# A change to a kernel

A Trainium2 kernel in raw Bass. Each change is traced through the code before it is run; then its result is given, and at the end why.

## The inputs

From the reference program:

~~~python
D_MODEL = 1024
BATCH = 1
SEQ = 256
DEPTH = 2
N_MIXERS = 2
N_RET = (DEPTH + 1) // 2
N_LRU = DEPTH // 2
RET_HEADS = D_MODEL // 256
RET_DK = 256
RET_DV = 2 * RET_DK
RET_QK_W = RET_HEADS * RET_DK
RET_V_W = RET_HEADS * RET_DV
RET_CHUNK = 128
ROPE_BASE = 10000.0
LRU_WIDTH = 1536
LRU_BLOCK = 256
LRU_BLOCKS = LRU_WIDTH // LRU_BLOCK
LRU_CONV = 4
LRU_C = 8.0
D_FF = ((8 * D_MODEL // 3 + 255) // 256) * 256
NORM_EPS = 1e-6
DEPTH_2 = 1
GRID_W = 64
CTX_LEN = 256
D_SSD = D_MODEL
SSD_HEADDIM = 64
SSD_HEADS = D_SSD // SSD_HEADDIM
SSD_GROUPS = 4
SSD_HEADS_PER_GROUP = SSD_HEADS // SSD_GROUPS
SSD_STATE = 128
CONV_W = 5
CHUNK = 128
CONV_DIM = D_SSD + 2 * SSD_GROUPS * SSD_STATE
D_FOURIER = D_MODEL // 2
FOURIER_GROUPS = 4
FOURIER_CH = D_FOURIER // FOURIER_GROUPS
D_MIX = D_SSD + D_FOURIER
D_PROJ = D_SSD + CONV_DIM + 2 * SSD_HEADS + D_FOURIER
N_EXPERT_GROUPS = 4
EXPERTS_PER_GROUP = 8
N_EXPERTS = N_EXPERT_GROUPS * EXPERTS_PER_GROUP
TOP_K_INNER = 2
def setup_inputs(seed=0):
    out = dict(first_inputs(seed))
    for name, value in second_inputs(seed + 1).items():
        if name != "x":
            out[name + "_2"] = value
    return out
def setup_inputs(seed=0):
    import zlib
    import numpy as np
    out = dict(_drawn_inputs(seed))
    spreads = {}
    factors = {'lru_gate_b': 14.461,
     'ctx_2': 4.232,
     'norm1_2': 2.885,
     'conv_b_2': 8.0,
     'd_skip_2': 200.0,
     'ssd_norm_2': 3.546,
     'b_rg_2': 21.957,
     'b_re_2': 18.345,
     'norm2_2': 3.251}
    for name, (base, spread) in spreads.items():
        noise = np.random.default_rng([zlib.crc32(name.encode()), seed]).standard_normal(out[name].shape)
        drawn = base * np.exp(spread * noise) if base else spread * noise
        out[name] = jnp.asarray(drawn.astype(out[name].dtype))
    for name, factor in factors.items():
        out[name] = (out[name] * factor).astype(out[name].dtype)
    return out
~~~

## The kernel

This version passes the check below. Parts that the changes do not touch are left out, as marked.

~~~python
from contextlib import ExitStack
import numpy as np
import concourse.bass as bass
from concourse import mybir
F32 = mybir.dt.float32
F32R = mybir.dt.float32r
I32 = mybir.dt.int32
ALU = mybir.AluOpType
ACT = mybir.ActivationFunctionType
AX_X = mybir.AxisListType.X
P = 128
T = 256
D = 1024
KD = D // P
EPS = 1e-6
HEADS, DK, DV = 4, 256, 512
# ... lines 17 to 23 left out
SH, SP_, SG_, SN = 16, 64, 4, 128
KX, KB = D // P, SG_ * SN // P
# ... lines 26 to 29 left out
NG, NJ, FE = 4, 8, 512
NE = NG * NJ
KE = FE // P
CAP = 64
UNIT = 4096
BPU = UNIT // P
BPC = 8
CHUNK = BPC * P
SPLIT = 3
RING = 6
# ... lines 40 to 64 left out
SLOT = [u % DENSE_SLOTS for u in range(DENSE)]
TURN = [SLOT[:u].count(SLOT[u]) for u in range(DENSE)]
DENSE_USES = [SLOT.count(i) for i in range(RING)]
# ... lines 68 to 71 left out
                          ("ret_out", KV * KD), ("ffn_in0", 2 * KF * KD), ("ffn_out0", KF * KD), ("lru_u", KL * KD),
                          ("lru_y", KL * KD), ("ffn_in1", 2 * KF * KD), ("ffn_out1", KF * KD)):
    CHUNK_AT[_name] = _n, _blocks_of // BPC
    _n += _blocks_of // BPC
CHUNKS = _n
OUTER = ("ret_g", "ffn_in0", "lru_u", "ffn_in1")
# ... lines 78 to 84 stand in the diff
_tiles("g", 8)
_tiles("v", 8)
_tiles("q", 4)
_tiles("k", 4)
def _mod(*units):
# ... lines 90 to 141 left out
_tiles("t_tok", 4)
_tiles("route", 2)
for _n, _item in enumerate(_seq):
    TILE[_item] = _n
def two_blocks(nc, a, out):
    ctx = ExitStack()
    with ctx:
# ... lines 149 to 152 left out
        def over(of, off, name, *dims):
            return nc.alloc_sbuf_tensor_at(name, [P, *dims], F32R, offset=base[of] + 4 * off)
        def sem(name):
            return ctx.enter_context(nc.semaphore(name))
        ps = ctx.enter_context(nc.psum_tensor("ps", [P, 8, 512], F32))
        base = {}
        ring = [sb(f"ring{s}", [P, UNIT]) for s in range(RING)]
        X = sb("X", [P, KD, T])
        ones = sb("ones", [P, P])
        ident = sb("ident", [P, P])
        upper = sb("upper", [P, P])
        iota = sb("iota", [P, CAP])
# ... lines 165 to 172 left out
        small = sb("small", [P, 640])
# ... lines 174 to 176 left out
        HM = sb("HM", [P, 2 * KD, T])
        SQ = sb("SQ", [P, KD, T])
        work = sb("work", [P, 13888])
        H, M = HM[:, 0:KD, :], HM[:, KD:2 * KD, :]
        flat_hm = HM[:, :, :].rearrange("p a b -> p (a b)")
        flat_sq = SQ[:, :, :].rearrange("p a b -> p (a b)")
        flat_cst = cst[:, :]
        def cut(v, *dims):
            if len(dims) == 1:
                return v
            if len(dims) == 2:
                return v.rearrange("p (a b) -> p a b", b=dims[1])
            return v.rearrange("p (a b c) -> p a b c", b=dims[1], c=dims[2])
        def at(off, *dims, of=None):
            return cut((work if of is None else of)[:, off:off + int(np.prod(dims))], *dims)
# ... lines 192 to 215 left out
        la = at(0, KL, T)
        lr_tail = at(12324, KL - KD, T)
        sp8, nsp8 = small[:, 96:96 + KL], small[:, 108:108 + KL]
        lsp = at(120, 3, KL, of=small)
        def r_tiles(i, n=1):
            return M[:, i:i + n, :] if i < KD else lr_tail[:, i - KD:i - KD + n, :]
        hcat = cut(flat_hm, KD, 2 * T)
        pad3 = at(0, 3, 2, T + 2 * CPAD)
        conv2 = at(1024, 2, 2, T, of=flat_sq)
        wctx = act2[:, :, 0:T]
        ctxT = at(1560, KD, T)
        xs_lat, b_lat, c_lat = at(1560, KX, T), at(3608, KB, T), at(4632, KB, T)
        xs_tok, b_tok = at(5656, 4, D), at(9752, 2, KB * P)
        mix = at(10776, KX + FG, T)
        h0 = at(0, SG_, 512, of=flat_sq)
        dtx, dta, dtb, dtc = (flat_sq[0:ND, 512 * i:512 * i + 512] for i in range(4))
        scr = flat_cst[0:ND, 2048:2560]
        wfour = at(2048, FG, P, of=flat_cst)
        elog, sneg, stot = small[0:ND, 161:162], small[0:ND, 160:161], small[0:ND, 162:163]
        tok6 = at(256, 6, ND, of=small)
        nega = at(448, 2, ND, of=small)
        xw = cut(flat_hm, 4, D)
        rmask, decm = at(0, 2, 2, 384, of=flat_hm), at(1536, 2, 2, 384, of=flat_hm)
        ce = at(3072, 2, 512, of=flat_hm)
        cbx = at(0, 2, 384)
        ccs = cst[:, 0:256]
# ... lines 242 to 258 stand in the diff
        slot_used = [sem(f"slot_used{i}") for i in range(RING)]
        bank_full = [sem(f"bank_full{i}") for i in range(ROT)]
        bank_read = [sem(f"bank_read{i}") for i in range(ROT)]
        s = {n: sem(n) for n in (
            "ld_vec", "rtok_full", "rtok_ready", "g_ready", "gate_hi", "gate_lo",  "ld_glob", "ld_ret", "ld_ssd", "ld_ctx", "ld_wdt", "ld_wfour", "ld_route",
            "ones_set", "csil_zero", "csil_ready", "w_hi_ready", "w_lo_ready", "chunk_used", "in_hi_ready", "in_lo_ready",
            "sq_ready", "osq_ready", "sum_ready", "silu_ready", "hid_ready", "gy_ready", "pool_ready", "pool_step", "stats_full", "rstd_ready", "scaled_ready", "h_ready", "x_ready", "rope_done",
            "on_ready", "omv_ready", "osd_ready", "pads_zero", "uc_ready", "lsp_dve", "lsp_act", "a_ready",
            "th_ready", "lsq_arg", "lsq_ready", "go_ready", "mod_full", "mod_ready", "conv_ready", "wt_ready",
# ... lines 268 to 274 stand in the diff
            if t >= ROT:
                pe.wait_ge(bank_read[t % ROT], t // ROT)
        def await_full(eng, t):
            eng.wait_ge(bank_full[t % ROT], t // ROT + 1)
        def await_read(eng, t):
            eng.wait_ge(bank_read[t % ROT], t // ROT + 1)
        def chunks_by(name, j):
            first, count = CHUNK_AT[name]
            if name == "ret_v":
                return first + 4 * (j + 1) + 2
            if name == "ret_out" or name.startswith("ffn_out"):
                return min(first + -(-2 * (j + 1) * (KV if name == "ret_out" else KF) // BPC) + 2, CHUNKS)
            if name in OUTER and j < 4:
                return first + 10 + j // 2
            upto = first + 2 * (j + 1) + 2
            return min(upto, first + count) if name == "lru_y" else upto
        def await_unit(eng, u):
            if u:
                eng.wait_ge(slot_full[SLOT[u]], 16 * (TURN[u] + (SLOT[u] != 0)))
# ... lines 294 to 300 left out
        def await_norm(eng, n):
            kind, i = NORMS[n]
            if kind == "ffn":
                await_read(eng, TILE[f"ffn_in{i}", KF - 1])
# ... lines 305 to 312 left out
        def _(sp):
            sp.dma_start(vec[:, :], a["vec"]).then_inc(s["ld_vec"], 16)
            for j, piece in enumerate(("x", "w", "x", "w", "x", "x", "w", "w")):
# ... lines 316 to 318 left out
                else:
                    n = (None, 0, None, 1, None, None, 2, 3)[j]
                    part = slice(n * CHUNK, (n + 1) * CHUNK)
                    sp.dma_start(ring[0][:, part], a["dense"][0][:, part]).then_inc(first_in[n], 16)
            for u in range(1, DENSE):
                if TURN[u]:
                    sp.wait_ge(slot_used[SLOT[u]], TURN[u])
                sp.dma_start(ring[SLOT[u]][:, :], a["dense"][u]).then_inc(slot_full[SLOT[u]], 16)
            def load_expert(n, unit):
                i = EXPERT_SLOT[n]
                sp.dma_start(ring[i][:, :], a["experts"][bass.ds(unit, 1)].rearrange("u p n -> (u p) n")).then_inc(
                    slot_full[i], 16)
            def expert_rest(done):
                with sp.Fori(0, EXPERT_UNITS // RING - 1) as b:
                    for n in range(RING):
                        early = 2 if n >= RING - 2 else 1
                        sp.wait_ge(slot_used[EXPERT_SLOT[n]], b + done + (DENSE_USES[EXPERT_SLOT[n]] + early))
                        load_expert(n, b * RING + n + RING)
            sp.wait_ge(s["chunk_used"], CHUNKS)
            for n in range(RING):
                if EXPERT_SLOT[n] != PART_SLOT:
                    sp.wait_ge(slot_used[EXPERT_SLOT[n]], DENSE_USES[EXPERT_SLOT[n]])
# ... lines 341 to 343 left out
            n_rounds = sp.value_load(rounds[0:1, 0:1], min_val=1, max_val=T // CAP)
            with sp.If(n_rounds > 1):
                with sp.Fori(1, n_rounds) as r:
                    for n in range(RING):
                        early = 1 if n >= RING - 2 else 0
                        sp.wait_ge(slot_used[EXPERT_SLOT[n]], r * (EXPERT_UNITS // RING) + (DENSE_USES[EXPERT_SLOT[n]] + early))
# ... lines 350 to 352 left out
            sp.dma_start(out, H).then_inc(s["out_done"], 16)
            sp.wait_ge(s["out_done"], 16)
        @block.gpsimd
        def _(pool):
# ... lines 357 to 359 left out
            pool.dma_start(iota[:, :], a["glob"][:, 0:CAP]).then_inc(s["ld_glob"], 16)
            pool.dma_start(ident[:, :], a["glob"][:, CAP:CAP + P]).then_inc(s["ld_glob"], 16)
            pool.dma_start(upper[:, :], a["glob"][:, CAP + P:CAP + 2 * P]).then_inc(s["ld_glob"], 16)
            pool.dma_start(wdt[:, :, :], a["wdt"]).then_inc(s["ld_wdt"], 16)
            steps = [0]
            def settle(x):
                x.then_inc(s["pool_step"], 1)
                steps[0] += 1
                pool.wait_ge(s["pool_step"], steps[0])
# ... lines 369 to 380 left out
            for j in range(KL):
                await_read(pool, TILE["lru_u", j] if j < KL // 2 else TILE["lru_y", j - KL // 2])
# ... lines 383 to 385 left out
            await_read(pool, TILE["ffn_out1", 3])
# ... lines 387 to 393 left out
        def _(pe):
# ... lines 395 to 401 left out
            def mm(o, l, r, start, stop, inc=None):
                i = pe.matmul(o, l, r, start=start, stop=stop)
                if left:
                    assert inc is None
                    i.then_inc(left.pop(), 1)
                elif inc is not None:
                    i.then_inc(inc, 1)
# ... lines 409 to 482 left out
            def mod_cols(i):
                await_read(pe, TILE["mod", i])
# ... lines 485 to 550 left out
            def values(h):
                await_read(pe, TILE[f"s{h}", 0])
                await_read(pe, TILE["v", 2 * h + 1])
# ... lines 554 to 559 left out
            def turn_head(h):
                for tau in range(2):
                    t = TILE[f"t{h}", tau]
                    await_room(pe, t)
                    await_read(pe, TILE[f"o{h}", tau])
# ... lines 565 to 656 left out
            await_read(pe, TILE["turn", KX + KB - 1])
            await_read(pe, TILE["turn", KX + KB - 2])
# ... lines 659 to 667 left out
            for kind, i in head_order():
# ... lines 669 to 681 left out
                else:
# ... lines 683 to 685 left out
                    if i == 0:
                        await_read(pe, TILE["state", 2])
                        await_read(pe, TILE["state", 3])
# ... lines 689 to 691 left out
                    dm, par = decm[:, i % 2], i % 2
                    state_of = h0[:, i // 4, :]
                    lo = (i % 4) * SP_
# ... lines 695 to 701 left out
            def fourier(g):
                t = TILE["dft", 3 * g]
                await_room(pe, t)
                if g == 0:
                    await_read(pe, TILE["ssd_f", 1])
# ... lines 707 to 711 left out
                await_read(pe, t)
                for n, (tau, part, tab) in enumerate(((0, 0, clx), (1, 0, clx), (0, 1, slx), (1, 1, slx))):
                    lo = tau * 256 + part * P
# ... lines 715 to 717 left out
                await_read(pe, t + 1)
# ... lines 719 to 723 left out
            gemm("mix_out", "mix_out", KD, KX + FG, lambda c: mix[:, c, :],
                 lambda c: pe.wait_ge(s["h_ready"], KD * 2 + c + 1) if c < KX else await_read(pe, TILE["dft", 3 * (c - KX) + 2]))
# ... lines 726 to 730 left out
            for tau in range(2):
                for half in range(2):
                    tt = TILE["t_tok", 2 * tau + half]
                    await_room(pe, tt)
                    turned(tt, [H[:, 4 * half + c, tau * P:(tau + 1) * P] for c in range(4)])
            await_room(pe, t)
            for tau in range(2):
                for c in range(KD):
                    mm(bank(t)[:, tau * 64:tau * 64 + NG + NE], H[:, c, tau * P:(tau + 1) * P], wroute[:, c, :],
                       c == 0, c == KD - 1, bank_full[t % ROT] if tau == 1 and c == KD - 1 else None)
            t = TILE["route", 1]
            await_room(pe, t)
            pe.wait_ge(s["msk_ready"], 1)
            mm(bank(t)[:, 0:NE], upper[:, :], msk[:, 0, :], True, True)
            mm(bank(t)[:, NE:2 * NE], ones[:, :], msk[:, 0, :], True, False)
# ... lines 746 to 753 stand in the diff
            def scatter(use0, n0, par):
                for part in range(4):
# ... lines 756 to 805 stand in the diff
                                for e in range(2):
                                    lo = c * D + half * 512
# ... lines 808 to 813 stand in the diff
        @block.scalar
        def _(act):
            steps = [0]
            def fn(o, i, f, inc=None, **kw):
                x = act.activation(o, i, f, **kw)
                if inc is not None:
                    x.then_inc(inc, 1)
                return x
            def settle(x):
                x.then_inc(s["act_step"], 1)
                steps[0] += 1
                act.wait_ge(s["act_step"], steps[0])
            def read(t, o, f=ACT.Copy, cols=512, **kw):
                await_full(act, t)
                fn(o, bank(t)[:, 0:cols], f, bank_read[t % ROT], **kw)
# ... lines 829 to 844 left out
            def next_input(i, name, units):
                first = CHUNK_AT[name][0]
# ... lines 847 to 868 left out
            def mixer_out(name, before=None):
                for j in range(4):
# ... lines 871 to 873 left out
                    await_full(act, t)
# ... lines 875 to 879 left out
            def weights_hi(upto):
                for n in range(chunk[0], upto):
                    u, lo = CHUNK_UNIT[n]
# ... lines 883 to 899 left out
            for j in range(8):
                weights_hi(chunks_by("ret_g", j))
                await_read(act, TILE["g", j])
# ... lines 903 to 918 left out
            def gate_hi(h):
                for tau in range(2):
                    await_read(act, TILE[f"t{h}", tau])
                    part = slice(tau * P, (tau + 1) * P)
# ... lines 923 to 932 left out
            def ffn(layer):
                for j in range(KF // 2):
                    weights_hi(chunks_by(f"ffn_in{layer}", 2 * j))
                    await_read(act, TILE[f"ffn_in{layer}", 2 * j])
# ... lines 937 to 941 left out
            for j in range(KL // 2):
                t = TILE["lru_u", j]
                weights_hi(chunks_by("lru_u", j))
                await_full(act, t)
# ... lines 946 to 955 left out
            for n in range(KL // 2):
                for gate in range(2):
                    t = TILE["lru_gate", 2 * n + gate]
                    await_full(act, t)
# ... lines 960 to 965 left out
            await_read(act, TILE["lru_gate", KL - 1])
            await_read(act, TILE["lru_gate", KL - 2])
            for n in range(3):
                for i in range(4 * n, 4 * n + 4):
                    fn(la[:, i, :], r_tiles(i)[:, 0, :], ACT.Exp, s["a_ready"] if i % 4 == 3 else None,
                       scale=nsp8[:, i:i + 1])
# ... lines 972 to 975 left out
                for i in range(4 * n, 4 * n + 4):
                    fn(r_tiles(i)[:, 0, :], r_tiles(i)[:, 0, :], ACT.Tanh, s["th_ready"] if i % 4 == 3 else None,
                       scale=sp8[:, i:i + 1])
# ... lines 979 to 998 left out
            def padded(m):
                t = TILE["ssd_in", m]
                await_full(act, t)
# ... lines 1002 to 1013 left out
            def turned_tile(m):
                t = TILE["turn", m]
                await_full(act, t)
# ... lines 1017 to 1047 left out
            for h in range(SH):
                t = TILE["row", h]
                await_full(act, t)
# ... lines 1051 to 1053 left out
                await_read(act, t)
                if h >= 2:
                    if h % 2 == 0:
                        act.wait_ge(s["even_head"], h // 2)
                    else:
                        await_full(act, TILE["y", (h - 2) // 2])
# ... lines 1060 to 1066 left out
            def fourier(g):
                t = TILE["dft", 3 * g]
                read(t, zz[:, g % 2, :])
                read(t + 1, spec[:, g % 2, :], cols=T)
                read(t + 2, mix[:, KX + g, :], cols=T)
            fourier(0)
            inv_rms(10)
            for g in range(1, FG):
                fourier(g)
            squares(X, lambda j: await_read(act, TILE["mix_out", j]))
            inv_rms(11)
# ... lines 1078 to 1107 stand in the diff
        def _(dve):
            steps = [0]
            def settle(x):
                x.then_inc(s["dve_step"], 1)
                steps[0] += 1
                dve.wait_ge(s["dve_step"], steps[0])
            def tt(o, x, y, op, inc=None):
                i = dve.tensor_tensor(out=o, in0=x, in1=y, op=op)
                if inc is not None:
                    i.then_inc(inc, 1)
                return i
            def ts(o, x, s1, op0, s2=None, op1=None, inc=None):
                i = dve.tensor_scalar(o, x, s1, s2, op0, op1) if op1 is not None else dve.tensor_scalar(o, x, s1, None, op0)
                if inc is not None:
                    i.then_inc(inc, 1)
                return i
            def stt(o, x, sc, y, op0, op1, inc=None):
                i = dve.scalar_tensor_tensor(out=o, in0=x, scalar=sc, in1=y, op0=op0, op1=op1)
                if inc is not None:
                    i.then_inc(inc, 1)
                return i
            MUL, ADD, SUB, MAX, EQ = ALU.mult, ALU.add, ALU.subtract, ALU.max, ALU.is_equal
            def log1p_end(e, w, l, x, o):
                settle(ts(w, w, 1.0, SUB))
                settle(stt(o, w, 0.0, w, EQ, ADD))
# ... lines 1133 to 1139 left out
            def weights_lo(upto):
                for n in range(chunk[0], upto):
                    u, lo = CHUNK_UNIT[n]
# ... lines 1143 to 1163 left out
            def next_input(i, name):
                first = CHUNK_AT[name][0]
# ... lines 1166 to 1189 left out
            for j in range(8):
# ... lines 1191 to 1193 left out
                await_full(dve, t)
# ... lines 1195 to 1211 left out
            for kind, dst in (("q", q), ("k", k)):
                for h in range(HEADS):
                    t = TILE[kind, h]
                    weights_lo(chunks_by(f"ret_{kind}", h))
                    await_full(dve, t)
# ... lines 1217 to 1220 left out
                    await_read(dve, t)
                    tt(dst[:, 2 * h, :], rope_tmp[:, 0, 0:T], rope_tmp[:, 1, T:2 * T], SUB)
                    tt(dst[:, 2 * h + 1, :], rope_tmp[:, 0, T:2 * T], rope_tmp[:, 1, 0:T], ADD, s["rope_done"])
            def decayed(h):
                t = TILE[f"s{h}", 0]
                await_full(dve, t)
                tt(sT[:, h % 2, :], bank(t)[:, 0:384], decay[:, h, :], MUL, bank_read[t % ROT])
            def head_norm(h):
                for tau in range(2):
                    j, t = 2 * h + tau, TILE[f"o{h}", tau]
                    await_full(dve, t)
# ... lines 1232 to 1238 left out
            def gated(h):
                for tau in range(2):
                    t = TILE[f"t{h}", tau]
                    await_full(dve, t)
# ... lines 1243 to 1246 left out
            def gate_lo(h):
                for tau in range(2):
                    t = TILE[f"t{h}", tau]
                    dve.wait_ge(s["gate_hi"], 2 * h + tau + 1)
                    hi, lo = (x[:, 4 * h:4 * h + 4, tau * P:(tau + 1) * P] for x in (sg_hi, sg_lo))
# ... lines 1252 to 1258 left out
            def ffn(layer):
                for j in range(KF // 2):
# ... lines 1261 to 1266 left out
                    await_full(dve, tg)
                    tt(hid, cut(bank(tg), 2, T), rstd2, MUL, bank_read[tg % ROT])
                    weights_lo(chunks_by(f"ffn_in{layer}", 2 * j + 1))
                    await_full(dve, tu)
                    tt(scaled_up, cut(bank(tu), 2, T), rstd2, MUL, bank_read[tu % ROT])
                    await_read(dve, tu)
# ... lines 1273 to 1280 left out
            first, count = CHUNK_AT["lru_u"][0], CHUNK_AT["lru_u"][1] + CHUNK_AT["lru_y"][1]
# ... lines 1282 to 1293 left out
            await_read(dve, TILE["lru_gate", KL - 1])
# ... lines 1295 to 1329 left out
            def conv(m):
                lo = 0 if m < KX + KB else 1
                await_read(dve, TILE["ssd_in", m])
# ... lines 1333 to 1345 left out
            await_full(dve, t)
# ... lines 1347 to 1349 left out
            await_read(dve, t)
# ... lines 1351 to 1359 left out
            for half in range(2):
                lo, hi = half * T, half * T + T
# ... lines 1362 to 1374 left out
            await_full(dve, t)
            dve.tensor_copy(tok6[:, :, :].rearrange("p a b -> p (a b)"), bank(t)[:, 0:6 * ND]).then_inc(bank_read[t % ROT], 1)
            await_read(dve, t)
            ts(nega[:, :, :], tok6[:, 0:2, :], -1.0, MUL, inc=s["tok6_ready"])
            for m in range(KX):
                await_read(dve, TILE["turn", m])
            await_full(dve, TILE["ssd_f", 1])
# ... lines 1382 to 1385 left out
            def y_out(pair):
                t = TILE["y", pair]
                await_full(dve, t)
                yx = xs_lat[:, pair, :]
                stt(yx, yx, col("d_skip", pair), bank(t)[:, 0:T], MUL, ADD, bank_read[t % ROT])
                await_read(dve, t)
                if pair == 0:
                    for j in range(4):
                        await_read(dve, TILE["ssd_z", j])
                tt(yx, yx, mix[:, pair, :], MUL, s["y_ready"])
            dve.wait_ge(s["ld_ssd"], 16)
            await_full(dve, TILE["state", SG_ - 1])
            for h in range(SH):
                if h % 4 == 0:
                    t = TILE["cb", h // 4]
                    await_full(dve, t)
# ... lines 1402 to 1408 left out
                    await_read(dve, t)
# ... lines 1410 to 1414 left out
                cg = c_lat[:, h // 4:h // 4 + 1, :].to_broadcast([P, 2, T])
                if h >= 2:
                    if h % 2 == 0:
                        dve.wait_ge(s["even_head"], h // 2)
                    else:
                        await_full(dve, TILE["y", (h - 2) // 2])
                tt(cut(ce[:, h % 2, :], 2, T), cut(act2[:, h % 2, :], 2, T), cg, MUL)
                dve.wait_ge(s["dec_ready"], h + 1)
                dm = decm[:, h % 2]
                for j in range(2):
                    mid = T - j * P
                    stt(dm[:, j, 0:mid], dm[:, j, 0:mid], tok6[:, 2 + j, h:h + 1], cbx[:, j, 0:mid], MUL, MUL)
                    stt(dm[:, j, mid:384], dm[:, j, mid:384], tok6[:, 2 + j, SH + h:SH + h + 1], cbx[:, j, mid:384], MUL,
# ... lines 1428 to 1432 left out
            for j in range(4):
                t = TILE["mix_out", j]
                await_full(dve, t)
                for m in range(2):
                    c = 2 * j + m
                    stt(X[:, c, :], bank(t)[:, m * T:(m + 1) * T], mod[:, 2 * KD + c, 0:1], X[:, c, :], MUL, ADD,
# ... lines 1439 to 1447 stand in the diff
            tt(logits[:, :, :], cut(bank(t)[:, 0:128], 2, 64)[:, :, 0:NG + NE], bias, ADD, bank_read[t % ROT])
            await_read(dve, t)
            def wide(x, n):
                return x.unsqueeze(2).to_broadcast([P, 2, n])
            def reduce(o, x, op):
                return dve.tensor_reduce(o, x, AX_X, op)
            def first_max(o, x, top, tmp, n):
                settle(reduce(top, x, MAX))
                settle(tt(o, x, wide(top, n), EQ))
                settle(tt(o, o, col("desc", NJ - n, n).unsqueeze(1).to_broadcast([P, 2, n]), MUL))
                settle(reduce(tmp, o, MAX))
                settle(tt(o, o, wide(tmp, n), EQ))
            def r2(i):
                return rt[:, i, 0:2]
            def r2n(i, n):
                return cut(rt[:, i, 0:2 * n], 2, n)
# ... lines 1464 to 1466 left out
            tt(r2n(0, NG), lg, wide(top, NG), SUB, s["exp_arg"])
            pick = rt[:, 16, 0:64].rearrange("p (t j g) -> p t j g", t=2, g=NG)
            le = logits[:, :, NG:NG + NE].rearrange("p t (g j) -> p t j g", g=NG)
            for tau in range(2):
                i = tt(pick[:, tau], le[:, tau], og[:, tau:tau + 1, :].to_broadcast([P, NJ, NG]), MUL)
            settle(i)
            ls, o1, o2, ls2 = r2n(5, NJ), r2n(6, NJ), r2n(7, NJ), r2n(8, NJ)
            for tau in range(2):
                i = reduce(ls[:, tau, :], pick[:, tau], ADD)
            settle(i)
            first_max(o1, ls, r2(9), tmp, NJ)
            settle(stt(ls2, o1, -3.0e38, ls, MUL, ADD))
            first_max(o2, ls2, r2(10), tmp, NJ)
            tt(r2(13), r2(10), r2(9), SUB, s["exp_arg"])
            settle(tt(r2n(11, NJ), o1, o2, ADD))
            for tau in range(2):
                i = tt(cut(msk[:, tau, :], NG, NJ), og[:, tau, :].unsqueeze(2).to_broadcast([P, NG, NJ]),
                       r2n(11, NJ)[:, tau:tau + 1, :].to_broadcast([P, NG, NJ]), MUL,
                       s["msk_ready"] if tau == 1 else None)
            dve.wait_ge(s["exp_ready"], 2)
            settle(reduce(r2(12), r2n(1, NG), ADD))
            settle(ts(r2(15), r2(14), 1.0, ADD))
# ... lines 1489 to 1493 left out
            settle(tt(r2n(21, NJ), r2n(19, NJ), r2n(20, NJ), ADD))
            for tau in range(2):
                i = tt(cut(gw[:, tau, :], NG, NJ), og[:, tau, :].unsqueeze(2).to_broadcast([P, NG, NJ]),
                       r2n(21, NJ)[:, tau:tau + 1, :].to_broadcast([P, NG, NJ]), MUL)
            settle(i)
            t = TILE["route", 1]
# ... lines 1500 to 1513 stand in the diff
                settle(stt(rt[:, 22, 1:2], rt[:, 22, 0:1], float(CAP * n), rt[:, 22, 1:2], ALU.is_gt, ADD))
            dve.tensor_copy(rounds[:, 0:1], rt[:, 22, 1:2]).then_inc(s["route_ready"], 1)
# ... lines 1516 to 1547 stand in the diff
            scatter_add(n_rounds * (5 * NE // 2), 0)
            dve.wait_ge(s["sc_free"], n_rounds * (5 * NE // 2) + 6)
            for c in range(KD):
                stt(X[:, c, :], macc[:, c, :], mod[:, 5 * KD + c, 0:1], X[:, c, :], MUL, ADD,
                    s["x_ready"])
            normed(12, lambda c: X[:, c, :], lambda c: H[:, c, :], lambda c: col("final", c))
# ... lines 1554 to 1564 left out
def _outer_blocks(w, tiles=None):
# ... lines 1566 to 1569 left out
    first = x[:, :BPC].transpose(0, 2, 1, 3)
    return _units(np.concatenate([first.reshape(P, -1), x[:, BPC:].reshape(P, -1)], 1))
# ... lines 1572 to 1593 left out
    for tau in range(2):
# ... lines 1595 to 1605 left out
def _layout(i):
    one = {n: np.asarray(x) for n, x in i.items()}
    wr = one["ret_w_in"][0]
    lo = 2 * HEADS * DK
# ... lines 1610 to 1683 left out
~~~

## The check

Each version is built for the chip and then run in the instruction-level simulator with its race detector on. The run must end, and the outputs must be finite and agree with the reference within bounds. A version can fail by a data race, a semaphore race, a deadlock, NaN or inf, wrong values, a read of memory that it has not written, or a refusal by the build. The simulator fills memory that was never written with NaN and refuses most reads of bytes that still belong to an earlier tile.

## Change 1, to the kernel above

~~~diff
--- before.py
+++ after.py
@@ -78,7 +78,7 @@
 CHUNK_UNIT = [(UNIT_AT[_name, _i * BPC // BPU], _i * BPC % BPU * P) for _name, (_f, _c) in CHUNK_AT.items()
               for _i in range(_c)]
 EXPERT_UNITS = 3 * NE
-BODY = 12
+BODY = 24
 TILE, _seq = {}, []
 def _tiles(name, n):
     _seq.extend((name, i) for i in range(n))
@@ -242,17 +242,20 @@
         clx, slx = at(256, 2, T, of=flat_cst), at(768, 2, T, of=flat_cst)
         smask = at(1280, 2, 384, of=flat_cst)
         zz, spec = at(0, 2, 512, of=flat_hm), at(1024, 2, T, of=flat_hm)
-        t_tok = cut(flat_hm[:, KD * T:2 * KD * T], 2, D)
+        t_hi, t_lo = over("HM", KD * T, "t_hi", 2, D), over("work", 11600, "t_lo", 2, D)
         macc = SQ
         wroute = at(0, KD, NG + NE)
         logits = at(288, 2, NG + NE)
-        posP, gateP = at(7360, NE // 2 + 1, 4), at(7428, NE // 2 + 1, 4)
+        posP, gateP = at(7360, NE // 4 + 1, 8), at(7432, NE // 4 + 1, 8)
         msk, gw, pos1 = at(512, 2, NE), at(576, 2, NE), at(640, 2, NE)
         rt = at(704, 24, 64)
-        S2, SGb, SGt = at(2240, 2, T), at(2752, 2, T), at(3264, 2, T)
-        xg = at(3776, KD, P)
+        S2, SGb = over("work", 2240, "S2", 2, 2, T), at(3264, 2, 2, T)
+        SGt, SGt_zero = over("work", 4288, "SGt", 2, T), at(4288, 2, T)
+        xg = at(7504, 2, KD, T)
         gs, hs, hT = at(4800, FE), at(5312, FE), at(6848, KE, P)
-        yp = at(5824, D)
+        yp_hi, yp_lo = over("work", 5824, "yp_hi", D), over("HM", 0, "yp_lo", D)
+        yp_zero = at(5824, D), at(0, D, of=flat_hm)
+        gcol = at(448, 2, 1, of=small)
         slot_full = [sem(f"slot_full{i}") for i in range(RING)]
         x_in = [sem(f"x_in{j}") for j in range(4)]
         first_in = [sem(f"first_in{j}") for j in range(4)]
@@ -268,7 +271,7 @@
             "dt_dve", "dt_act", "dt_ready", "tok6_ready", "xw_ready", "ea_ready", "dec_ready",
             "m_ready", "even_head", "y_ready", "exp_arg", "exp_ready", "msk_ready", "route_ready", "moe_init",
             "eq_ready", "sel_ready", "gath_full", "xg_ready", "sc_full", "sc_free", "gu_full", "gs_ready",
-            "hs_ready", "ht_full", "ht_ready", "y_full", "yp_ready", "out_done", "dve_step", "act_step")}
+            "hs_ready", "ht_full", "ht_ready", "y_full", "yp_ready", "ylo_ready", "thi_ready", "tlo_ready", "gcol_ready", "out_done", "dve_step", "act_step")}
         def bank(t):
             return ps[:, t % ROT, :]
         def await_room(pe, t):
@@ -746,8 +749,6 @@
             mm(bank(t)[:, NE:2 * NE], upper[:, :], msk[:, 1, :], False, True)
             mm(bank(t)[:, 2 * NE:3 * NE], ones[:, :], msk[:, 0, :], True, False)
             mm(bank(t)[:, 2 * NE:3 * NE], ones[:, :], msk[:, 1, :], False, True, bank_full[t % ROT])
-            for j in range(4):
-                await_read(pe, TILE["t_tok", j])
             pe.wait_ge(s["route_ready"], 1)
             pe.wait_ge(s["moe_init"], 1)
             n_rounds = pe.value_load(rounds[0:1, 0:1], min_val=1, max_val=T // CAP)
@@ -756,50 +757,61 @@
                     pe.wait_ge(s["sc_free"], use0 + (n0 + max(part, 1) + 1))
                     for m in range(2):
                         c = 2 * part + m
-                        i = pe.matmul(ps[:, 6 + (n0 + part) % 2, m * T:(m + 1) * T], yp[:, c * P:(c + 1) * P],
-                                      SGt[:, par, :], start=True, stop=True)
+                        o = ps[:, 6 + (n0 + part) % 2, m * T:(m + 1) * T]
+                        pe.matmul(o, yp_hi[:, c * P:(c + 1) * P], SGt[:, par, :], start=True, stop=False)
+                        i = pe.matmul(o, yp_lo[:, c * P:(c + 1) * P], SGt[:, par, :], start=False, stop=True)
                     i.then_inc(s["sc_full"], 1)
-            def gather(par, count):
-                pe.wait_ge(s["sel_ready"], count)
-                for c in range(KD):
+            def gather(tp, half, first):
+                for c in range(4 * half, 4 * half + 4):
+                    o = ps[:, first + c % 4 // 2, c % 2 * T:(c % 2 + 1) * T]
                     for tau in range(2):
-                        i = pe.matmul(ps[:, 2 + c // 4, (c % 4) * P:(c % 4 + 1) * P],
-                                      t_tok[:, tau, c * P:(c + 1) * P], S2[:, par, tau * P:(tau + 1) * P],
-                                      start=tau == 0, stop=tau == 1)
-                i.then_inc(s["gath_full"], 1)
-            gather(0, 1)
+                        for n, x in enumerate((t_hi, t_lo)):
+                            i = pe.matmul(o, x[:, tau, c * P:(c + 1) * P], S2[:, tp, tau, :], start=tau + n == 0,
+                                          stop=tau + n == 2)
+                    if c % 2:
+                        i.then_inc(s["gath_full"], 1)
+            pe.wait_ge(s["tlo_ready"], 4)
+            pe.wait_ge(s["sel_ready"], 1)
+            gather(0, 0, 2)
+            gather(0, 1, 4)
             with pe.Fori(0, n_rounds) as r:
                 with pe.Fori(0, EXPERT_UNITS // BODY) as b:
                     turns = r * (EXPERT_UNITS // BODY) + b
-                    for par in range(2):
-                        pair = turns * 2 + par
+                    for n in range(4):
+                        pair, tp, par = turns * 4 + n, n // 2, n % 2
                         def expert_weights(j):
                             i = EXPERT_SLOT[j]
-                            pe.wait_ge(slot_full[i], turns * (16 * BODY // RING) + 16 * (DENSE_USES[i] - (i == 0) + par + 1))
+                            pe.wait_ge(slot_full[i], turns * (16 * BODY // RING) + 16 * (DENSE_USES[i] - (i == 0) + n + 1))
                             left.append(slot_used[EXPERT_SLOT[(j - 2) % RING]])
                             return ring[i]
-                        pe.wait_ge(s["xg_ready"], pair * 2 + 2)
                         for up in range(2):
                             if up:
                                 pe.wait_ge(s["yp_ready"], pair + 1)
-                                scatter(turns * 10, 5 * par, 1 - par)
+                                pe.wait_ge(s["ylo_ready"], pair + 1)
+                                scatter(turns * 20, 5 * n, 1 - par)
                             w = expert_weights(2 * up), expert_weights(2 * up + 1)
                             for c in range(KD):
+                                if par == 0 and up == 0 and c % 2 == 0:
+                                    pe.wait_ge(s["xg_ready"], turns * 8 + (4 * tp + c // 2 + 1))
                                 for e in range(2):
-                                    mm(ps[e * CAP:(e + 1) * CAP, up, :], xg[:, c, e * CAP:(e + 1) * CAP],
+                                    lo = par * P + e * CAP
+                                    mm(ps[e * CAP:(e + 1) * CAP, up, :], xg[:, tp, c, lo:lo + CAP],
                                        w[e][:, c * FE:(c + 1) * FE], c == 0, c == KD - 1,
                                        s["gu_full"] if e == 1 and c == KD - 1 else None)
-                        pe.wait_ge(s["sc_free"], turns * 10 + (5 * par + 5))
+                        pe.wait_ge(s["sc_free"], turns * 20 + (5 * n + 5))
                         for tau in range(2):
-                            i = pe.transpose(ps[:, 6 + (5 * par + 4) % 2, tau * P:(tau + 1) * P],
-                                             SGb[:, par, tau * P:(tau + 1) * P], ident[:, :])
+                            i = pe.transpose(ps[:, 6 + (5 * n + 4) % 2, tau * P:(tau + 1) * P],
+                                             SGb[:, tp, tau, par * P:(par + 1) * P], ident[:, :])
                         i.then_inc(s["sc_full"], 1)
-                        gather(1 - par, pair + 2)
+                        pe.wait_ge(s["sel_ready"], turns * 2 + (tp + 2))
+                        gather(1 - tp, par, 2)
                         pe.wait_ge(s["hs_ready"], pair + 1)
                         for c in range(KE):
                             i = pe.transpose(ps[:, 0, c * P:(c + 1) * P], hs[:, c * P:(c + 1) * P], ident[:, :])
                         i.then_inc(s["ht_full"], 1)
                         pe.wait_ge(s["ht_ready"], pair + 1)
+                        if n == 0:
+                            pe.wait_ge(s["xg_ready"], turns * 8 + 4)
                         w = expert_weights(4), expert_weights(5)
                         for c in range(KE):
                             for half in range(2):
@@ -808,6 +820,7 @@
                                     mm(ps[e * CAP:(e + 1) * CAP, 4 + half, :], hT[:, c, e * CAP:(e + 1) * CAP],
                                        w[e][:, lo:lo + 512], c == 0, c == KE - 1,
                                        s["y_full"] if e == 1 and c == KE - 1 and half == 1 else None)
+            pe.wait_ge(s["ylo_ready"], n_rounds * (NE // 2) + 1)
             pe.wait_ge(s["yp_ready"], n_rounds * (NE // 2) + 1)
             scatter(n_rounds * (5 * NE // 2), 0, 1)
             norm_sums(squares_of_input(8))
@@ -1078,30 +1091,35 @@
             modulated(2, lambda c: H[:, c, :], lambda c: coef[:, 2, c:c + 1], lambda c: mod[:, 3 * KD + c, 0:1])
             for tau in range(2):
                 for half in range(2):
-                    read(TILE["t_tok", 2 * tau + half], t_tok[:, tau, half * 512:(half + 1) * 512])
+                    t = TILE["t_tok", 2 * tau + half]
+                    await_full(act, t)
+                    fn(t_hi[:, tau, half * 512:(half + 1) * 512], bank(t), ACT.Copy, s["thi_ready"])
             act.wait_ge(s["exp_arg"], 1)
             fn(rt[:, 1, 0:8], rt[:, 0, 0:8], ACT.Exp, s["exp_ready"])
             act.wait_ge(s["exp_arg"], 2)
             fn(rt[:, 14, 0:2], rt[:, 13, 0:2], ACT.Exp, s["exp_ready"])
             act.wait_ge(s["route_ready"], 1)
             n_rounds = act.value_load(rounds[0:1, 0:1], min_val=1, max_val=T // CAP)
-            def gathered(count):
-                act.wait_ge(s["gath_full"], count)
-                for half in range(2):
-                    fn(xg[:, 4 * half:4 * half + 4, :].rearrange("p a b -> p (a b)"), ps[:, 2 + half, :], ACT.Copy,
-                       s["xg_ready"])
-            gathered(1)
+            def gathered(tp, half, first, count):
+                for n in range(2):
+                    act.wait_ge(s["gath_full"], count + (n + 1))
+                    c = 4 * half + 2 * n
+                    fn(xg[:, tp, c:c + 2, :].rearrange("p a b -> p (a b)"), ps[:, first + n, :], ACT.Copy, s["xg_ready"])
+            gathered(0, 0, 2, 0)
+            gathered(0, 1, 4, 2)
             with act.Fori(0, n_rounds) as r:
                 with act.Fori(0, EXPERT_UNITS // BODY) as b:
-                    for par in range(2):
-                        pair = r * (NE // 2) + b * 2 + par
+                    turns = r * (EXPERT_UNITS // BODY) + b
+                    for n in range(4):
+                        pair, tp, par = turns * 4 + n, n // 2, n % 2
                         act.wait_ge(s["gu_full"], pair * 2 + 1)
                         fn(gs, ps[:, 0, :], ACT.Silu, s["gs_ready"])
                         act.wait_ge(s["ht_full"], pair + 1)
                         fn(hT[:, :, :].rearrange("p a b -> p (a b)"), ps[:, 0, :], ACT.Copy, s["ht_ready"])
-                        gathered(pair + 2)
+                        gathered(1 - tp, par, 2, turns * 8 + (2 * n + 4))
                         act.wait_ge(s["y_full"], pair + 1)
-                        fn(yp, ps[:, 4:6, :].rearrange("p a b -> p (a b)"), ACT.Copy, s["yp_ready"])
+                        act.wait_ge(s["gcol_ready"], pair + 1)
+                        fn(yp_hi[:, :], ps[:, 4:6, :].rearrange("p a b -> p (a b)"), ACT.Copy, s["yp_ready"], scale=gcol[:, par, :])
             squares(X, x_after(4))
             inv_rms(12)
         @block.vector
@@ -1439,9 +1457,15 @@
                         bank_read[t % ROT] if m == 1 else None)
             normed(11, lambda c: X[:, c, :], lambda c: H[:, c, :])
             dve.memset(macc[:, :, :], 0.0)
-            dve.memset(yp, 0.0).then_inc(s["yp_ready"], 1)
-            dve.memset(SGt[:, 0, :], 0.0).then_inc(s["sc_free"], 1)
-            dve.memset(SGt[:, 1, :], 0.0).then_inc(s["sc_free"], 1)
+            dve.memset(yp_zero[0], 0.0).then_inc(s["yp_ready"], 1)
+            dve.memset(SGt_zero[:, 0, :], 0.0).then_inc(s["sc_free"], 1)
+            dve.memset(SGt_zero[:, 1, :], 0.0).then_inc(s["sc_free"], 1)
+            for tau in range(2):
+                for half in range(2):
+                    t = TILE["t_tok", 2 * tau + half]
+                    part = slice(half * 512, (half + 1) * 512)
+                    dve.wait_ge(s["thi_ready"], 2 * tau + half + 1)
+                    tt(t_lo[:, tau, part], bank(t), t_hi[:, tau, part].bitcast(F32), SUB, s["tlo_ready"])
             t = TILE["route", 0]
             await_full(dve, t)
             bias = col("b_route", 0, NG + NE).unsqueeze(1).to_broadcast([P, 2, NG + NE])
@@ -1500,14 +1524,14 @@
             await_full(dve, t)
             dve.wait_ge(s["msk_ready"], 1)
             settle(stt(pos1[:, :, :], cut(bank(t)[:, 0:2 * NE], 2, NE), 1.0, msk[:, :, :], ADD, MUL))
-            pP = posP[:, 0:NE // 2, :].rearrange("p a (t e) -> p t a e", t=2)
-            gP = gateP[:, 0:NE // 2, :].rearrange("p a (t e) -> p t a e", t=2)
+            pP = posP[:, 0:NE // 4, :].rearrange("p a (t e) -> p t a e", t=2)
+            gP = gateP[:, 0:NE // 4, :].rearrange("p a (t e) -> p t a e", t=2)
             for tau in range(2):
-                ts(pP[:, tau], cut(pos1[:, tau, :], NE // 2, 2), 1.0, SUB)
-                i = ts(gP[:, tau], cut(gw[:, tau, :], NE // 2, 2), 1.0, MUL)
+                ts(pP[:, tau], cut(pos1[:, tau, :], NE // 4, 4), 1.0, SUB)
+                i = ts(gP[:, tau], cut(gw[:, tau, :], NE // 4, 4), 1.0, MUL)
             settle(i)
-            ts(posP[:, NE // 2, :], posP[:, 0, :], float(CAP), SUB)
-            settle(dve.tensor_copy(gateP[:, NE // 2, :], gateP[:, 0, :]))
+            ts(posP[:, NE // 4, :], posP[:, 0, :], float(CAP), SUB)
+            settle(dve.tensor_copy(gateP[:, NE // 4, :], gateP[:, 0, :]))
             settle(reduce(rt[:, 22, 0:1], bank(t)[:, 2 * NE:3 * NE], MAX))
             settle(ts(rt[:, 22, 1:2], rt[:, 22, 0:1], float(CAP), ALU.is_gt, 1.0, ADD))
             for n in range(2, T // CAP):
@@ -1516,32 +1540,40 @@
             dve.wait_ge(s["route_ready"], 1)
             ts(rt[:, 23, 0:1], rt[:, 22, 0:1], 1.0, MUL, inc=s["moe_init"])
             n_rounds = dve.value_load(rounds[0:1, 0:1], min_val=1, max_val=T // CAP)
-            iota4 = iota[:, :].unsqueeze(1).to_broadcast([P, 4, CAP])
+            iota8 = iota[:, :].unsqueeze(1).to_broadcast([P, 8, CAP])
             def scatter_add(use0, n0):
                 for part in range(4):
                     dve.wait_ge(s["sc_full"], use0 + (n0 + part + 1))
                     m2 = macc[:, 2 * part:2 * part + 2, :]
                     tt(m2, m2, cut(ps[:, 6 + (n0 + part) % 2, :], 2, T), ADD, s["sc_free"])
-            def select(lo, par, count):
-                pc = posP.rearrange("p a b -> p (a b)")[:, bass.ds(lo, 4)].unsqueeze(2).to_broadcast([P, 4, CAP])
-                gc = gateP.rearrange("p a b -> p (a b)")[:, bass.ds(lo, 4)].unsqueeze(2).to_broadcast([P, 4, CAP])
-                tt(cut(S2[:, par, :], 4, CAP), iota4, pc, EQ, s["eq_ready"])
+            def select(lo, tp, count):
+                pc = posP.rearrange("p a b -> p (a b)")[:, bass.ds(lo, 8)].unsqueeze(2).to_broadcast([P, 8, CAP])
+                gc = gateP.rearrange("p a b -> p (a b)")[:, bass.ds(lo, 8)].unsqueeze(2).to_broadcast([P, 8, CAP])
+                sel = cut(S2[:, tp, :, :].rearrange("p a b -> p (a b)"), 8, CAP)
+                tt(sel, iota8, pc, EQ, s["eq_ready"])
                 dve.wait_ge(s["eq_ready"], count)
-                tt(cut(SGb[:, par, :], 4, CAP), cut(S2[:, par, :], 4, CAP), gc, MUL, s["sel_ready"])
+                tt(cut(SGb[:, tp, :, :].rearrange("p a b -> p (a b)"), 8, CAP), sel.bitcast(F32), gc, MUL, s["sel_ready"])
             select(0, 0, 1)
+            dve.memset(yp_zero[1], 0.0).then_inc(s["ylo_ready"], 1)
             with dve.Fori(0, n_rounds) as r:
                 with dve.Fori(0, EXPERT_UNITS // BODY) as b:
                     turns = r * (EXPERT_UNITS // BODY) + b
-                    for par in range(2):
-                        pair = turns * 2 + par
-                        select(b * 8 + 4 * par + 4, 1 - par, pair + 2)
-                        scatter_add(turns * 10, 5 * par)
+                    for n in range(4):
+                        pair, tp, par = turns * 4 + n, n // 2, n % 2
+                        if par == 0:
+                            select(b * 16 + 8 * tp + 8, 1 - tp, turns * 2 + (tp + 2))
+                        scatter_add(turns * 20, 5 * n)
                         dve.wait_ge(s["gs_ready"], pair + 1)
                         dve.wait_ge(s["gu_full"], pair * 2 + 2)
                         tt(hs, gs, ps[:, 1, :], MUL, s["hs_ready"])
-                        dve.wait_ge(s["sc_full"], turns * 10 + (5 * par + 5))
-                        dve.tensor_copy(SGt[:, par, :], ps[:, 6 + (5 * par + 4) % 2, 0:T]).then_inc(s["sc_free"], 1)
-                dve.wait_ge(s["sel_ready"], (r + 1) * (NE // 2) + 1)
+                        dve.wait_ge(s["sc_full"], turns * 20 + (5 * n + 5))
+                        weighted = ps[:, 6 + (5 * n + 4) % 2, 0:T]
+                        dve.tensor_reduce(gcol[:, par, :], weighted, AX_X, ADD).then_inc(s["gcol_ready"], 1)
+                        ts(SGt[:, par, :], weighted, 0.0, ALU.is_gt, inc=s["sc_free"])
+                        dve.wait_ge(s["yp_ready"], pair + 2)
+                        stt(yp_lo[:, :], ps[:, 4:6, :].rearrange("p a b -> p (a b)"), gcol[:, par, :], yp_hi[:, :].bitcast(F32), MUL, SUB,
+                            s["ylo_ready"])
+                dve.wait_ge(s["sel_ready"], (r + 1) * (NE // 4) + 1)
                 ts(posP.rearrange("p a b -> p (a b)"), posP.rearrange("p a b -> p (a b)"), float(CAP), SUB,
                    inc=s["moe_init"])
                 dve.wait_ge(s["moe_init"], r + 2)
~~~

### Trace

1. Hunks in order:
 - BODY goes from 12 to 24.
 - Buffers: F32R views t_hi, t_lo, S2, SGt, yp_hi, yp_lo are added. posP, gateP, SGb and xg are resized or moved, and gcol is placed in small.
 - Five semaphores are added: ylo_ready, thi_ready, tlo_ready, gcol_ready, plus reuse of the rest.
 - PE drops its t_tok `await_read` loop. Scatter and gather become hi/lo pairs and the body holds four pairs.
 - ACT writes t_hi without `bank_read`, gathers by bank, and scales yp_hi by gcol.
 - DVE makes t_lo, selects eight columns, reduces gcol, builds a 0/1 SGt, and writes yp_lo.
 Correction to the count: that names four new semaphores, which is what the string adds.

2. Space in work, in floats. rt is 704..2240, S2 2240..3264, SGb 3264..4288, SGt 4288..4800, gs to 5312, hs to 5824, yp_hi to 6848, hT to 7360, posP 9*8 to 7432, gateP to 7504, xg 4096 to 11600, t_lo 2048 to 13648. The tensor holds 13888 and nothing overlaps. No allocation grows.

3. Do the moved buffers land on live data? t_lo covers part of mix (10776..13848), read by the mix_out gemm. DVE has passed `await_full` on all four mix_out tiles first. SGt_zero falls on old b_lat/c_lat and xg on xs_tok/b_tok, whose PE reads precede mix_out. yp_lo lies on H columns 0..1023. H is read by the t_tok turns and the route matmuls; DVE zeroes yp_lo only after route 0 and 1 were full. gcol sits on nega, used only in the SSD part. The closing `normed(12)` writes H after the last `sc_full`, hence after PE read yp_lo.

4. Are missing `bank_read` increments for t_tok fatal? `await_room` needs `t // ROT` on the tile's bank. Route 0 and 1 lie at most 5 tiles after t_tok 0, and no printed tile follows them, so a rotation of 6 or more never consults the missing counts. ROT's value is left out. The removed PE loop is replaced by `tlo_ready >= 4`, and DVE's t_lo read follows ACT's through `thi_ready`, so both readers are done and never share a bank at once. The route banks are read before `route_ready`.

5. Indices. `p a (t e)` with e=4 gives select columns tau*256+e*64, matching S2[:, tp, tau, :]. Pair par uses columns par*128+e*64 in xg and SGb. The last turn b=3, tp=1 selects lo=3*16+8+8=64, the extra group 8, equal to posP[0]-CAP. Each round subtracts CAP everywhere, so group 8 stays one round ahead. The bound is 72 columns, and 64+8=72.

6. Gather counts. PE increments gath_full on odd c: 4 initially, 2 per pair, 8 per turn. ACT waits 1,2,3,4, then at n=0 5,6, at n=3 11,12; the next turn starts at 13. xg_ready matches: tp=0 wants 1..4, tp=1 wants 5..8 (made at n=0,1), next turn 9..12. Each bank holds two 256-column groups run one after another; `start` is true at tau+n==0 and stop at 2, so the second group's bit clear does not hurt a finished one.

7. Can a gather overwrite an unread bank? At pair 0, PE has waited xg_ready through 4, which covers banks 2..5. At pair p, `yp_ready >= p+1` follows ACT's earlier gather copies on its FIFO queue. The down matmul into banks 4,5 needs DVE's read finished too: PE waited `ylo_ready >= p+1`, incremented by that very read. This holds at p=0 (memset), p=1 and the last pair.

8. S2/SGb reuse. sel_ready is 1 initially, turns*2+2 at n=0, +3 at n=2, as PE asks. DVE rewrites group 0 at n=2: its transposes were awaited at n=1 by sc_full 10, and its gathers precede the y_full behind yp_ready. Group 1 is rewritten next turn after the n=3 waits. The round-end wait is (r+1)*8+1 and 4 turns give 8.

9. Scatter counts. sc_free starts at 2 and rises 5 per pair, 20 per turn. At n=3, part 0 waits 17=2+15; the transpose waits 20, so parts 0..2 are added, which frees bank 6+19%2=7. The next turn begins in bank 6, with 20 even. The final scatter uses 80*n_rounds and SGt[1], the last pair's. DVE's reduce and is_gt read one bank; the increment is on the later of the two on one FIFO queue, so the reduce has finished as well.

10. Is gcol stale for DVE's own `stt`? DVE waits `yp_ready >= pair+2`, which ACT raises after `gcol_ready >= pair+1`; the reduce has completed. This also puts ACT's bank 4,5 read before DVE's, so no bank collision. The Trainium skill's PSUM page calls even two reads of one bank by different engines an error, so that order matters. ACT's next yp_hi write waits y_full, which lies behind ylo_ready, so it cannot overtake DVE's read.

11. Deadlock? In pair 0 DVE selects, adds four scatters (PE needs only the memset counts), writes hs, then gcol. PE does its transposes and gather before hs_ready. ACT copies hT and xg, then waits y_full and gcol_ready. DVE waits last. No edge returns. Weight waits give 16*24/6=64 per turn, one use per slot per pair, and SP's loops do not depend on BODY.

12. Values. A select column has at most one token, so the reduced row is its gate and is_gt gives the 0/1 mask. hi is the rounded f32r value, and lo is computed as y*g-hi, so hi+lo restores it. An empty slot has gate 0 and mask 0. A gate of 0 adds nothing anyway.

13. Legality. The t_lo `tt` and the yp_lo `stt` each read one PSUM tensor and one SBUF tensor. Both matmul operands are F32R in gather and scatter, and F32 stays with F32 elsewhere. SGt and yp are zeroed through F32 views of the same bytes before PE reads. ACT Copy takes a [P,1] scale, which the Trainium skill's ScalarE page allows as a pointer operand.

14. Forecast: no fault found. The riskiest access is DVE's second read of banks 4,5 against the next down matmul, closed by `pe.wait_ge(s["ylo_ready"], pair + 1)`. What remains open is the unseen ROT and a builder rule on F32R views, neither decided by printed lines. A pass is expected.

Verdict before the run: it passes the check (chance of passing: 85 in 100).

### Result

The version read memory that it had not written, or went out of bounds.

~~~text
RuntimeError: Attempt to read data for sbuf tensor yp_hi_65 (id: 48) accessed memory that's potentially conflicting with
  - work (line 150, 
~~~

## Trying a fix

The message, cut after "line 150,", refuses a read through `yp_hi` of bytes that still belong to `work`. `yp_hi` is a separate F32R tensor at floats 5824 to 6847 of `work`. Its first reader is pair 0's scatter, before ACT has written it; its only earlier writer there is `dve.memset(yp_zero[0], 0.0)`, where `yp_zero[0]` is `at(5824, D)`, a view of `work`. The change's zeroing views set this off. `t_hi`, `t_lo` and `S2` are written under the names that PE reads. The same slip stands at `SGt_zero` (`work`) and `yp_zero[1]` (`HM`). A repair must write the zeros through `yp_hi`, `SGt` and `yp_lo`. Copying from the zeroed `macc` also keeps the F32R output form already used for `SGt`, and needs a wait after the `macc` memset.

~~~diff
--- before.py
+++ after.py
@@ -251,9 +251,8 @@
         rt = at(704, 24, 64)
         S2, SGb = over("work", 2240, "S2", 2, 2, T), at(3264, 2, 2, T)
-        SGt, SGt_zero = over("work", 4288, "SGt", 2, T), at(4288, 2, T)
+        SGt = over("work", 4288, "SGt", 2, T)
         xg = at(7504, 2, KD, T)
         gs, hs, hT = at(4800, FE), at(5312, FE), at(6848, KE, P)
         yp_hi, yp_lo = over("work", 5824, "yp_hi", D), over("HM", 0, "yp_lo", D)
-        yp_zero = at(5824, D), at(0, D, of=flat_hm)
         gcol = at(448, 2, 1, of=small)
         slot_full = [sem(f"slot_full{i}") for i in range(RING)]
@@ -1457,8 +1456,8 @@
                         bank_read[t % ROT] if m == 1 else None)
             normed(11, lambda c: X[:, c, :], lambda c: H[:, c, :])
-            dve.memset(macc[:, :, :], 0.0)
-            dve.memset(yp_zero[0], 0.0).then_inc(s["yp_ready"], 1)
-            dve.memset(SGt_zero[:, 0, :], 0.0).then_inc(s["sc_free"], 1)
-            dve.memset(SGt_zero[:, 1, :], 0.0).then_inc(s["sc_free"], 1)
+            settle(dve.memset(macc[:, :, :], 0.0))
+            ts(yp_hi[:, :], flat_sq[:, 0:D], 1.0, MUL, inc=s["yp_ready"])
+            ts(SGt[:, 0, :], flat_sq[:, 0:T], 1.0, MUL, inc=s["sc_free"])
+            ts(SGt[:, 1, :], flat_sq[:, 0:T], 1.0, MUL, inc=s["sc_free"])
             for tau in range(2):
                 for half in range(2):
@@ -1555,5 +1554,5 @@
                 tt(cut(SGb[:, tp, :, :].rearrange("p a b -> p (a b)"), 8, CAP), sel.bitcast(F32), gc, MUL, s["sel_ready"])
             select(0, 0, 1)
-            dve.memset(yp_zero[1], 0.0).then_inc(s["ylo_ready"], 1)
+            ts(yp_lo[:, :], flat_sq[:, 0:D], 1.0, MUL, inc=s["ylo_ready"])
             with dve.Fori(0, n_rounds) as r:
                 with dve.Fori(0, EXPERT_UNITS // BODY) as b:
~~~

Each buffer's first zeros are now written under the name that PE reads, so neither `work` nor `HM` owns those bytes at the first scatter. `yp_ready`, `sc_free` and `ylo_ready` keep their counts, and `settle` adds one counted step before the loops. `flat_sq` stays zero until the first `scatter_add`, which waits for `sc_full`; PE raises that only after waiting for `yp_ready`, `sc_free` and `ylo_ready`, which the four copies increment. No space is added. The remaining risk is a later fault that the early stop hid, such as a numeric bound or an unseen bank count. Chance of passing: 82 in 100.

The patched version passed the check.

The pass agrees with the message: the first zeros of `yp_hi` had to be written under the name that PE reads. The message does not name `SGt` or `yp_lo`; that they needed the same repair is read from the code. The repair only quiets the check: the same zeros reach the same addresses as before, and the patched version was not run on a chip. It gives up the memsets' independence of `macc`, since the copies wait for it through `settle`. No hunk was tested alone. One phrase of the try is false: "its only earlier writer there". `xs_tok, b_tok = at(5656, 4, D), at(9752, 2, KB * P)` puts `xs_tok` over those bytes too, so the memset was the last earlier writer.

## Why change 1 failed

The rule, from the message and the stated check, is that most reads must go through the tensor that last owns the bytes. Before the change, `yp` and `SGt` were `at` views of `work`, so their zeroing and their reads shared one tensor. By the code's offsets, `base[of] + 4 * off`, and the semaphore waits, a chip would read those zeros: only the checker objects (not run on a chip). The lines that fill `base` are left out; for `yp_hi` the message itself shows the overlap with `work`.

The trace in hindsight. Step 13 went wrong: "SGt and yp are zeroed through F32 views of the same bytes before PE reads." As a statement about the bytes it holds, but as a ground for legality it fails, because it took equal addresses as enough. `over` calls `nc.alloc_sbuf_tensor_at(name, ...)`, so each call makes a new tensor, while `at` slices `work` or `HM`. Step 2 had placed `yp_hi` inside `work` without asking who writes it first under that name. Step 14 then named an ordering risk as the worst and left views of F32R as an unknown builder rule.

Step 11 is also wrong in its aside "PE needs only the memset counts". With `use0 + (n0 + max(part, 1) + 1)`, parts 2 and 3 of pair 0 wait for `sc_free` 3 and 4, which the first two `scatter_add` parts give. Those adds wait only for earlier parts, so no deadlock follows.

Step 9 rests the end of `tensor_reduce` on "one FIFO queue". The Trainium skill's VectorE page warns that, without a wait, same-engine reads of fresh results can be stale, but these two instructions only read the bank and neither reads the other's result, so that warning does not make the step false. The patched version keeps those lines.

To carry over. When a change gives existing SBUF bytes a second tensor through an allocation at an offset, find the first write under each new name, and see that it covers the bytes before the first read under that name. The same question arises when the old tensor is read again. An initialising memset through the old tensor does not count for this checker, even with equal bytes and sound waits.
